# A change to a kernel

A Trainium2 kernel in Tile. Each change is traced through the code before it is run; then its result is given, and at the end why.

## The inputs

From the reference program:

~~~python
D_MODEL = 1024
BATCH = 1
SEQ = 2048
DEPTH = 1
D_MIX = 2 * D_MODEL
D_SSD = D_MIX // 2
SSD_HEAD_DIM = 64
SSD_HEADS = D_SSD // SSD_HEAD_DIM
SSD_GROUPS = 2
HEADS_PER_GROUP = SSD_HEADS // SSD_GROUPS
D_STATE = 128
SSD_CONV = 4
CHUNK = 128
D_XBC = D_SSD + 2 * SSD_GROUPS * D_STATE
D_CF = D_MIX - D_SSD
CF_KERNEL = 31
D_FF = 4 * D_MODEL
D_IN_PROJ = D_SSD + D_XBC + SSD_HEADS + 2 * D_CF
EPS = 1e-5
kernel_name = "hymba_style_ssd_conformer_hybrid"
_first_inputs = setup_inputs
_narrow_inputs = setup_inputs
~~~

The reference program's inputs, by name, type and shape:

~~~text
x: float32 [1, 2048, 1024]
c: float32 [1, 1024]
w_ada: float32 [1, 1024, 6144]
b_ada: float32 [1, 6144]
norm_mix_w: float32 [1, 1024]
w_in: float32 [1, 1024, 4624]
conv_ssd_w: float32 [1, 4, 1536]
conv_ssd_b: float32 [1, 1536]
dt_bias: float32 [1, 16]
a_log: float32 [1, 16]
d_skip: float32 [1, 16]
ssd_norm_w: float32 [1, 1024]
conv_cf_w: float32 [1, 31, 1024]
conv_cf_b: float32 [1, 1024]
cf_ln_w: float32 [1, 1024]
cf_ln_b: float32 [1, 1024]
w_out: float32 [1, 2048, 1024]
norm_mlp_w: float32 [1, 1024]
w_mlp1: float32 [1, 1024, 4096]
w_mlp2: float32 [1, 4096, 1024]
norm_final_w: float32 [1024]
~~~

## The kernel

This version passes the check below. Parts that the changes do not touch are left out, as marked.

~~~python
from contextlib import ExitStack, contextmanager
import concourse.bass as bass
import concourse.tile as tile
from concourse import mybir
from concourse.masks import make_identity, make_upper_triangular
from concourse._compat import with_exitstack
F32 = mybir.dt.float32
F32R = mybir.dt.float32r
AF = mybir.ActivationFunctionType
ALU = mybir.AluOpType
MULT, ADD, SUB, MAX, MIN = ALU.mult, ALU.add, ALU.subtract, ALU.max, ALU.min
P = 128
S = 2048
D = 1024
KT = D // P
HALF = 1024
Q = 512
CH = 128
H = 16
DS = 128
TAPS = 31
EPS = 1e-5
HP = 16
C_C = 0
C_BADA = 8
C_NMIX = C_BADA + 48
C_NMLP = C_NMIX + 8
C_SNW = C_NMLP + 8
C_LNW = C_SNW + 8
C_LNB = C_LNW + 8
C_CFB = C_LNB + 8
C_D = C_CFB + 8
C_SB = C_D + 8
C_SW = C_SB + 12
C_CFW = C_SW + 48
C_DTB = C_CFW + 8 * TAPS
C_AL = C_DTB + 16
C_NF = C_AL + 16
NV = C_NF + 8
@with_exitstack
def tile_layer(ctx, tc, x, w_ada, w_mod, vecs, w_in, w_dt, w_out, w1, w2, out):
    nc = tc.nc
    V, A, G, T = nc.vector, nc.scalar, nc.gpsimd, nc.tensor
    def pool(name, bufs, **kw):
        return ctx.enter_context(tc.tile_pool(name=name, bufs=bufs, **kw))
    cp = pool("cp", 1)
    mm = pool("mm", 5, space=bass.MemoryType.PSUM)
    sm = pool("sm", 2, space=bass.MemoryType.PSUM)
    bm = pool("bm", 1, space=bass.MemoryType.PSUM)
    dp = pool("dp", 1, space=bass.MemoryType.DRAM)
    count = [0]
    def nm(s):
        count[0] += 1
        return f"{s}{count[0]}"
    turns = {}
    def t_turn(tag, n, shape, dt=F32):
        i = turns.get(tag, 0)
        turns[tag] = i + 1
        return cp.tile(shape, dt, tag=f"{tag}{i % n}", name=nm(f"{tag}{i % n}_"))
    class Deal:
        def __init__(self, *ids):
            self.ids, self.n = ids, 0
        def __call__(self, dt=F32):
            self.n += 1
            i = self.ids[(self.n - 1) % len(self.ids)]
            return cp.tile([P, D], dt, tag=f"big{i}", name=nm(f"big{i}_"))
    def r2(t):
        return t.rearrange("p (a b) -> p a b", a=2)
    def t_tp(shape=None):
        t = t_turn("tp", 8, [P, D])
        return t if shape is None else t.rearrange("p (a b) -> p a b", a=shape)
    def t_at(tag, dt=F32):
        return cp.tile([P, D], dt, tag=tag, name=nm(f"{tag}_"))
    def t_sp(n=Q):
        return t_turn("sp", 3, [P, Q])[:, :n]
    def t_cu(shape):
        v = t_turn("cu", 2, [P, 2 * (HP + Q)])
        a, b = shape[1:]
        return v[:, : a * b].rearrange("p (a b) -> p a b", a=a)
    def t_ca(n=Q):
        return t_turn("ca", 5, [P, HP + Q])[:, :n]
    def t_cc():
        i = turns.get("cc", 0)
        turns["cc"] = i + 1
        tag = ("up0", "up1", "state", "cc")[i % 4]
        return cp.tile([P, Q], F32, tag=tag, name=nm(f"{tag}_"))
    def t_st(tag):
        return t_turn(tag, 2, [P, 4])
    def t_mm():
        return mm.tile([P, Q], F32, tag="mm", name=nm("mm"))
    def t_sm():
        return sm.tile([P, Q], F32, tag="sm", name=nm("sm"))
    def t_bm():
        return bm.tile([P, Q], F32, tag="bm", name=nm("bm"))
    def t_cp(shape, name, dt=F32):
        return cp.tile(shape, dt, tag=name, name=name)
    def t_dr(shape, name):
        return dp.tile(shape, F32, tag=name, name=name)
    @contextmanager
    def later(off=1000000):
        a = tc.cur_priority
        tc.cur_priority = a + off
        yield
        tc.cur_priority = a + 1
    @contextmanager
    def urgent():
        a = tc.cur_priority
        tc.cur_priority = 0
        yield
        tc.cur_priority = a + 1
    def f(ap):
        return ap.bitcast(F32)
    ident = t_cp([P, P], "ident")
    make_identity(nc, ident)
    tri = t_cp([P, P], "tri")
    make_upper_triangular(nc, tri, val=1.0, diag=True)
    ones = t_cp([P, P], "ones")
    G.memset(ones, 1.0)
    eps = t_cp([P, 1], "eps")
    G.memset(eps, EPS)
    vec = t_cp([P, NV], "vec")
    nc.sync.dma_start(vec, vecs)
    def col(base, j=0):
        return vec[:, base + j : base + j + 1]
    cs = t_cp([P, KT], "cs")
    A.activation(cs, vec[:, C_C : C_C + KT], AF.Silu)
    def ada_vec(i, half, dst):
        c0 = i * D + half * Q
        tmp = []
        def sums():
            acc = t_cu([P, 2, Q])[:, 0, :]
            tmp.append(acc)
            for k in range(KT):
                wt = t_ca()
                nc.gpsimd.dma_start(wt, w_ada[k * P : (k + 1) * P, c0 : c0 + Q])
                if k == 0:
                    V.tensor_scalar(acc, wt, cs[:, :1], None, MULT)
                else:
                    V.scalar_tensor_tensor(acc, wt, cs[:, k : k + 1], acc, MULT, ADD)
        def total():
            ps = t_sm()
            for j in range(4):
                T.matmul(ps[:, j : j + 1], lhsT=tmp[0][:, j * P : (j + 1) * P], rhs=ones[:, :1], start=True, stop=True)
            h = slice(half * 4, half * 4 + 4)
            V.tensor_tensor(dst[:, h], ps[:, :4], vec[:, C_BADA + c0 // P : C_BADA + c0 // P + 4], ADD)
        return sums, total
    def scale_of(dst, base, j=0, n=KT):
        d = dst[:, j : j + n]
        V.scalar_tensor_tensor(d, d, 1.0, vec[:, base + j : base + j + n], ADD, MULT)
    def rsqrt(src, n, dst, tmp_a, tmp_b):
        A.activation(tmp_a, src, AF.Sqrt, bias=eps, scale=1.0 / n)
        V.tensor_scalar(tmp_b, src, 1.0 / n, EPS, MULT, ADD)
        V.reciprocal(dst, tmp_a)
        V.tensor_tensor(tmp_a, dst, dst, MULT)
        V.tensor_tensor(tmp_a, tmp_a, tmp_b, MULT)
        V.tensor_scalar(tmp_a, tmp_a, -0.5, 1.5, MULT, ADD)
        V.tensor_tensor(dst, dst, tmp_a, MULT)
    def chan_rsqrt(sq, n, nt=4, ps_tile=None, pre=""):
        ps_tile = ps_tile or t_sm
        return bcast(rsqrt_rows(sq, n, nt, ps_tile, pre), nt, ps_tile)
    def rsqrt_rows(sq, n, nt=4, ps_tile=t_sm, pre=""):
        pc = ps_tile()
        for t in range(nt):
            T.matmul(pc[:, t : t + 1], lhsT=sq[:, t * P : (t + 1) * P], rhs=ones[:, :1], start=True, stop=True)
        rs = t_st(pre + "rs")
        rsqrt(pc[:, :nt], n, rs[:, :nt], t_st(pre + "ra")[:, :nt], t_st(pre + "rb")[:, :nt])
        return rs
    def bcast(rs, nt=4, ps_tile=t_sm):
        ps = ps_tile()
        for t in range(nt):
            T.matmul(ps[:, t * P : (t + 1) * P], lhsT=rs[:, t : t + 1].to_broadcast([P, P]), rhs=ident, start=True, stop=True)
        return ps
    def lead_rs(xs, sq):
        for k in range(KT):
            sq_add(sq, xs[k], k == 0)
        return rsqrt_rows(sq, D)
    def lead_h(src, k, dst):
        h = r2(dst)
        tmp = t_sp()
        A.activation(tmp, src, AF.Identity, scale=g_mix[:, k : k + 1], bias=s_mix[:, k : k + 1])
        A.activation(h[:, 0, :], tmp, AF.Copy)
        V.tensor_tensor(h[:, 1, :], tmp, f(h[:, 0, :]), SUB)
        return h
    def sq_add(sq, src, first):
        o = sq if first else t_sp()
        A.activation(o, src, AF.Square)
        if not first:
            V.tensor_tensor(sq, sq, o, ADD)
    def t_sq():
        return t_turn("sq", 1, [P, Q])
    pend = []
    def nop():
        pass
    def tick(n=1):
        for _ in range(min(n, len(pend))):
            pend.pop(0)()
    def norm_x(q, g, res):
        tmp = {}
        def load():
            res.extend(load_x(q))
            tmp["sq"] = t_sq()
            for k in range(KT):
                sq_add(tmp["sq"], res[k], k == 0)
        def rows():
            tmp["rs"] = rsqrt_rows(tmp["sq"], D)
        def scale():
            rs = bcast(tmp["rs"])
            for k in range(KT):
                V.scalar_tensor_tensor(res[k], res[k], g[:, k : k + 1], rs, MULT, MULT)
        return [load, rows, scale]
    def norm_h(src, sh, dst):
        h = r2(dst)
        A.activation(h[:, 0, :], src, AF.Identity, bias=sh)
        V.scalar_tensor_tensor(h[:, 1, :], src, sh, f(h[:, 0, :]), ADD, SUB)
        return h
    def t_wr():
        return t_turn("wr", 3, [P, D])
    def split_w(src, dst=None):
        raw = t_wr()
        nc.sync.dma_start(raw, src)
        hi, lo = dst or (t_turn("wh", 2, [P, D], F32R), t_turn("wl", 2, [P, D], F32R))
        with urgent():
            A.activation(hi, raw, AF.Copy)
            V.tensor_tensor(lo, raw, f(hi), SUB)
        return hi, lo
    def block_mm(ps, whl, acts, ks=range(KT)):
        hi, lo = whl
        for k in ks:
            a = acts[k]
            c = slice(k * P, (k + 1) * P)
            T.matmul(ps, lhsT=hi[:, c], rhs=a[:, 0, :], start=(k == 0), stop=False)
            T.matmul(ps, lhsT=hi[:, c], rhs=a[:, 1, :], start=False, stop=False)
            T.matmul(ps, lhsT=lo[:, c], rhs=a[:, 0, :], start=False, stop=(k == KT - 1))
    u_d = [t_dr([P, 2, HP + S // 2], f"u_d{t}") for t in range(KT)]
    v_d = [t_dr([P, KT, 4, 2, P], f"v_d{h}") for h in range(2)]
    m_d = [t_dr([P, 2 * KT, Q], f"m_d{q}") for q in range(4)]
    x2_d = [[t_dr([P, D], f"x2_d{h}_{t}") for t in range(KT)] for h in range(2)]
    hid_d = [[t_dr([P, D], f"hid_d{h}_{t}") for t in range(32)] for h in range(2)]
    p1_d = [[t_dr([P, Q], f"p1_d{h}_{e}") for e in range(8)] for h in range(2)]
    ac_d = [t_dr([P, P], f"ac_d{h}") for h in range(2)]
    def load_x(q):
        res = []
        for j in range(4):
            t = t_tp(2)
            nc.sync.dma_start(t, x[q, :, 2 * j : 2 * j + 2, :])
            res += [t[:, 0, :], t[:, 1, :]]
        return res
    g_mix = t_cp([P, KT], "g_mix")
    s_mix = t_cp([P, KT], "s_mix")
    x0 = load_x(0)
    sq1 = t_cu([P, 2, Q])[:, 0, :]
    dt_raw = t_turn("up", 2, [P, HP + Q])[:, :P].rearrange("p (k h) -> p k h", h=H)
    nc.sync.dma_start(dt_raw, w_dt)
    dt_w = t_cp([P, KT, 2 * H], "dt_w", F32R)
    A.activation(dt_w[:, :, :H], dt_raw, AF.Copy)
    V.tensor_tensor(dt_w[:, :, H:], dt_raw, f(dt_w[:, :, :H]), SUB)
    stk = t_cp([2 * H, H], "stk")
    V.tensor_tensor(stk, ident[: 2 * H, :H], ident[: 2 * H, H : 2 * H], ADD)
    def dt_mm(ps, acts, ks):
        for k in ks:
            a = acts[k]
            T.matmul(ps[: 2 * H], lhsT=dt_w[:, k, :], rhs=a[:, 0, :], start=(k == 0), stop=False)
            T.matmul(ps[: 2 * H], lhsT=dt_w[:, k, :], rhs=a[:, 1, :], start=False, stop=(k == KT - 1))
    a_neg = t_cp([P, H], "a_neg")
    A.activation(a_neg, vec[:, C_AL : C_AL + H], AF.Exp)
    V.tensor_scalar(a_neg, a_neg, -1.0, None, MULT)
    state = t_cp([P, 2, Q], "state")
    V.memset(state, 0.0)
    halo = t_cp([P, 12, 3], "halo")
    G.memset(halo, 0.0)
    zpad = t_cp([P, 2, HP], "zpad")
    G.memset(zpad, 0.0)
    for t in range(KT):
        nc.gpsimd.dma_start(u_d[t][:, :, :HP], zpad)
    hsum = t_cp([P, KT, 16], "hsum")
    cw3 = vec[:, C_CFW : C_CFW + KT * TAPS].rearrange("p (t k) -> p t k", k=TAPS)
    G.tensor_copy(hsum[:, :, 0:1], cw3[:, :, 0:1])
    cw4 = cw3[:, :, 1:TAPS].rearrange("p t (i two) -> p t i two", two=2)
    V.tensor_tensor(hsum[:, :, 1:16], cw4[:, :, :, 0], cw4[:, :, :, 1], ADD)
    def conv_cf(half, t):
        L = Q
        u = t_cu([P, 2, HP + L])
        nc.gpsimd.dma_start(u, u_d[t][:, :, half * L : half * L + HP + L])
        x0, x1 = u[:, 0, :], u[:, 1, :]
        def w(k):
            return col(C_CFW, t * TAPS + k)
# ... lines 287 to 292 left out
        c = t_ca()
        A.activation(c, s[:, HP : HP + L], AF.Identity, scale=hsum[:, t, 15:16], bias=col(C_CFB, t))
        for i in range(1, 16):
            V.scalar_tensor_tensor(a, x0[:, HP - i : HP - i + L], w(30 - 2 * i), a, MULT, ADD)
            if i < 15:
                V.scalar_tensor_tensor(b, x1[:, HP - 1 - i : HP - i + L], w(29 - 2 * i), b, MULT, ADD)
            V.scalar_tensor_tensor(c, s[:, HP - i : HP - i + L], hsum[:, t, 15 - i : 16 - i], c, MULT, ADD)
        V.tensor_tensor(c, c, b[:, 1 : L + 1], SUB)
        V.tensor_tensor(c, c, a, SUB)
        V.scalar_tensor_tensor(a, a, col(C_CFB, t), b[:, 0:L], ADD, ADD)
        nc.gpsimd.dma_start(v_d[half][:, t, :, 0, :], a.rearrange("p (i n) -> p i n", n=P))
        nc.gpsimd.dma_start(v_d[half][:, t, :, 1, :], c.rearrange("p (i n) -> p i n", n=P))
    def ln_cf(q, i):
        W = 256
        ts = slice(i * W, (i + 1) * W)
        vs = []
        for j in range(2):
            v = t_cu([P, 4, W])
            nc.gpsimd.dma_start(v, v_d[q // 2][:, 4 * j : 4 * j + 4, (q % 2) * 2 + i].rearrange("p k two n -> p k (two n)"))
            vs.append(v)
        yield
        sa = t_ca().rearrange("p (j w) -> p j w", w=W)
        V.tensor_tensor(sa, vs[0][:, 0:2, :], vs[0][:, 2:4, :], ADD)
        V.tensor_tensor(sa, sa, vs[1][:, 0:2, :], ADD)
        V.tensor_tensor(sa, sa, vs[1][:, 2:4, :], ADD)
        V.tensor_tensor(sa[:, 0, :], sa[:, 0, :], sa[:, 1, :], ADD)
        yield
        ps = t_bm()
        T.matmul(ps[:, :W], lhsT=ones, rhs=sa[:, 0, :], start=True, stop=True)
        mu = sa[:, 1, :]
        A.activation(mu, ps[:, :W], AF.Copy, scale=1.0 / D)
# ... lines 324 to 340 left out
    def ln_steps(half):
        for qq in range(2):
            for i in range(2):
                yield from ln_cf(half * 2 + qq, i)
    def rest_of_ada():
        st = [ada_vec(2 + i, half, dst) for i, dst in enumerate(mods) for half in range(2)]
        def step(n):
            if n:
                st[n - 1][1]()
            if n < 8:
                st[n][0]()
            else:
                scale_of(g_mlp, C_NMLP)
        return [lambda n=n: step(n) for n in range(9)]
    mods = [t_cp([P, KT], n) for n in ("gate1", "s_mlp", "g_mlp", "gate2")]
    gate1, s_mlp, g_mlp, gate2 = mods
    ln = [ln_steps(0), ln_steps(1)]
    ada = rest_of_ada()
    def ln_step(half):
        next(ln[half], None)
    def ids(*ranges):
        return Deal(*(i for a, n in ranges for i in range(a, a + n)))
    def plan_of(m0, m1, b, t2, t3, t4):
        slots = [i for r in (b, t2, t3, t4) for a, n in r for i in range(a, a + n)]
        return [ids(*m0), ids(*m1), ids(*b), ids(*t2), ids(*t3), ids(*t4), Deal(*slots[0:8:2], *slots[1:8:2], *slots[8:]),
                [f"big{i}" for i in slots[-2:]], [f"big{i}" for i in slots[-4:-2]]]
    plan = [
        plan_of([(0, 16)], [(16, 8), (0, 8)], [(8, 8)], [(24, 4)], [(16, 8)], [(0, 8)]),
        plan_of([(16, 12), (0, 4)], [(4, 8), (16, 8)], [(24, 4), (0, 4)], [(12, 4)], [(4, 8)], [(16, 8)]),
    ]
    def mix_prep(q, n, deal):
        k = n if q % 2 else (n + KT) % (2 * KT)
        r = t_wr().rearrange("p (a b) -> p a b", a=2)
        nc.sync.dma_start(r, m_d[q][:, k : k + 2, :])
        res = []
        for i in range(2):
            m = r2(deal(F32R))
            src, hi, lo = r[:, i, :], m[:, 0, :], m[:, 1, :]
            if k >= KT:
                src = src.rearrange("p (j two n) -> p j n two", j=2, two=2)
                hi, lo = (o.rearrange("p (j n two) -> p j n two", j=2, two=2) for o in (hi, lo))
            A.activation(hi, src, AF.Copy)
            V.tensor_tensor(lo, src, f(hi), SUB)
            res.append(m)
        return res
# ... lines 386 to 389 left out
    for half in range(2):
# ... lines 391 to 403 left out
            def mod_sum(sg):
                if sg in PE_STAGES:
                    return
                acc = accs[sg] = t_ca()
                for k in range(KT):
                    wt = wts[sg][k // 2][:, k % 2, :]
                    if k == 0:
                        V.tensor_scalar(acc, wt, cs[:, :1], None, MULT)
                    else:
                        V.scalar_tensor_tensor(acc, wt, cs[:, k : k + 1], acc, MULT, ADD)
            def mod_row(sg, ps, js):
                for k in (k for j in js for k in (2 * j, 2 * j + 1)):
                    T.matmul(ps[:1], lhsT=cs[:, k : k + 1], rhs=wts[sg][k // 2][:, k % 2, :], start=(k == 0), stop=(k == KT - 1))
# ... lines 417 to 475 left out
        for qq in range(2):
# ... lines 477 to 486 left out
        NH = 8 * H
        def hb16(ap):
            return ap[:, None, :].to_broadcast([P, 8, H])
# ... lines 490 to 512 left out
        ps = t_sm()
# ... lines 514 to 528 left out
        def proj(blk):
            whl = held[blk] if blk in pre else split_w(w_in[blk])
            r = list(pre.get(blk, []))
            for qq in range(len(r), 2):
                ps = t_mm()
                block_mm(ps, whl, hq[qq])
                r.append(ps)
            return r
# ... lines 537 to 549 left out
        def glu_mul(t, pa, pb):
            for qq in range(2):
                sg = t_sp()
                A.activation(sg, pb[qq], AF.Sigmoid)
                u = t_sp().rearrange("p (two i) -> p two i", two=2)
                V.tensor_tensor(u.rearrange("p two i -> p i two"), pa[qq].rearrange("p (i two) -> p i two", two=2), sg.rearrange("p (i two) -> p i two", two=2), MULT)
                o = HP + (half * 2 + qq) * (Q // 2)
                nc.sync.dma_start(u_d[t][:, :, o : o + Q // 2], u)
        def ssd_chunk(g, c, bc, xs):
# ... lines 559 to 563 left out
            E = t_tp(8)
# ... lines 565 to 587 left out
            def hb64(ap):
                return ap[:, c, hs].unsqueeze(2).to_broadcast([P, 8, 64])
# ... lines 590 to 607 left out
            for j in range(4):
                xv = xs[j][:, l0 : l0 + CH]
                V.scalar_tensor_tensor(xv, xv, col(C_D, g * 4 + j), ps4[:, j * P : (j + 1) * P], MULT, ADD)
        def gate_mul(j, qq, xs, acc, ps):
            v = xs[j][:, qq * Q : (qq + 1) * Q]
            z = t_sp()
            A.activation(z, ps, AF.Silu)
            V.tensor_tensor(v, v, z, MULT)
            sq_add(acc[qq], v, j == 0)
        def gate_norm(g, qq, xs, acc):
            tmp, md = {}, m_d[half * 2 + qq]
            def rows():
                tmp["rs"] = rsqrt_rows(acc[qq], Q, pre="g")
            def scale():
                tsl = slice(qq * Q, (qq + 1) * Q)
                rs = bcast(tmp["rs"])
                for j in range(4):
                    V.scalar_tensor_tensor(xs[j][:, tsl], xs[j][:, tsl], col(C_SNW, g * 4 + j), rs, MULT, MULT)
                    nc.sync.dma_start(md[:, g * 4 + j, :], xs[j][:, tsl])
            return [nop, rows, nop, scale]
        for g in range(2):
            end = g == 1
            def step(n=1):
                tick(n)
                if half == 1 and end:
                    ln_step(0)
                if ada:
                    ada.pop(0)()
# ... lines 636 to 693 left out
        with later():
            for t in range(KT):
                conv_cf(half, t)
    def mix_q(q, acts, x2, side, whl=None):
        qs = slice((q % 2) * Q, (q % 2) * Q + Q)
        sq = t_turn("ga", 2, [P, Q])
        n = 0
        ws = [w_out[m, pos if q % 2 else 1 - pos] for mg in (0, 4) for pos in range(2) for m in range(mg, mg + 4)]
# ... lines 702 to 727 left out
    def load_x2(half, qq):
        x2 = x2s[half]
        if not x2:
            x2 += [t_at(f"tp{m}") for m in range(KT)]
        for m in range(KT):
            nc.sync.dma_start(x2[m][:, qq * Q : (qq + 1) * Q], x[half * 2 + qq, :, m, :])
    KP = KT // 2
    def split(src, hi, lo):
        A.activation(hi, src, AF.Copy)
        V.tensor_tensor(lo, src, f(hi), SUB)
    def split_x(src, deal):
        t = r2(deal(F32R))
        split(src, t[:, 0, :], t[:, 1, :])
        return t
    def mix(half, m0):
        x2 = x2s[half]
        d_m1, d_b, d_t2, d_t3, d_t4 = plan[half][1:6]
        hx = {b: [None] * KP for b in ("b11", "b21", "b22", "t1", "t2", "t3", "t4")}
        tmp = {}
        qs = [slice(qq * Q, (qq + 1) * Q) for qq in range(2)]
        def rows(qq, sq):
            tmp["rs"] = rsqrt_rows(sq, D)
        def spread():
            tmp["b"] = t_sq()
            A.activation(tmp["b"], bcast(tmp["rs"]), AF.Copy)
        def normed(k, qq):
            t = x2[k][:, qs[qq]]
            V.scalar_tensor_tensor(t, t, g_mlp[:, k : k + 1], tmp["b"], MULT, MULT)
            A.activation(t, t, AF.Identity, bias=s_mlp[:, k : k + 1])
            return t
        def first(kp):
            for j, b in enumerate(("b11", "b21")):
                hx[b][kp] = split_x(normed(2 * kp + j, 0), d_b)
        m1 = []
        def side(n):
            tick()
            if half == 0:
                ln_step(0)
            if n in (6, 7, 8, 9, 12, 13, 14, 15):
                m1.extend(mix_prep(half * 2 + 1, len(m1), d_m1))
        def keep(q):
            for m in range(KT):
                nc.gpsimd.dma_start(x2_d[half][m][:, qs[q]], x2[m][:, qs[q]])
        sq = mix_q(half * 2, m0, x2, side)
        keep(0)
        pend.extend([nop, lambda sq=sq: rows(0, sq), nop, spread] + [lambda kp=kp: first(kp) for kp in range(KP)])
        sq = mix_q(half * 2 + 1, m1, x2, lambda n: tick())
        tick(len(pend))
        keep(1)
        def second():
            yield
            rows(1, sq)
            yield
            spread()
            yield
            h = lambda k, qq: x2[k][:, qs[qq]]
            for kp in range(KP):
                j0, j1 = 2 * kp, 2 * kp + 1
                normed(j0, 1)
                normed(j1, 1)
                V.tensor_tensor(h(j0, 0), h(j0, 1), h(j0, 0), SUB)
                t2 = t_sp()
                V.tensor_tensor(t2, h(j1, 1), h(j0, 0), ADD)
                hx["t2"][kp] = split_x(t2, d_t2)
                V.tensor_tensor(h(j1, 0), h(j1, 0), t2, SUB)
                V.tensor_tensor(h(j0, 1), h(j0, 1), h(j1, 1), ADD)
                yield
            for b, j, qq, d in (("t3", 0, 1, d_t3), ("t1", 0, 0, d_t3), ("t4", 1, 0, d_t4), ("b22", 1, 1, d_t4)):
                for kp in range(KP):
                    hx[b][kp] = split_x(h(2 * kp + j, qq), d)
                    if kp % 2:
                        yield
        return hx, second()
    SEQ = (("a11", "b11"), ("a12", "b21"), ("s2", "t2"), ("s3", "t3"), ("s1", "t1"), ("a22", "t4"), ("s4", "b22"))
    NU = 16
    NE = 8
    WC0 = (None, None, "wh0", "wl0", "wh1", "wl1", "wh0")
    WC = ("tp2", "tp3", "tp4", "wl1", "wh0", "wl0", "wh1")
    def t_raw(src, tag=None):
        t = t_at(tag) if tag else t_wr()
        nc.sync.dma_start(t, src)
        return t
    def w1_prep(sums0):
        x, y = r2(t_raw(w1[0])), r2(t_raw(w1[1]))
        for mp in range(NU):
            src = dict(a11=x[:, 1, :], a22=x[:, 0, :], a12=y[:, 1, :])
            for n in range(2 if mp < NE else 0, 7):
                if n == 2:
                    s, u = (r2(t_at(t)) for t in (("tp0", "tp1") if mp else sums0))
                    V.tensor_tensor(s, y[:, 0:1, :].to_broadcast([P, 2, Q]), x, SUB)
                    V.tensor_tensor(u[:, 0, :], x[:, 1, :], s[:, 0, :], SUB)
                    V.tensor_tensor(u[:, 1, :], y[:, 1, :], u[:, 0, :], SUB)
                    src.update(s1=s[:, 0, :], s3=s[:, 1, :], s2=u[:, 0, :], s4=u[:, 1, :])
                    if mp + 1 < NU:
                        x1 = r2(t_raw(w1[2 * mp + 2]))
                t = r2(t_at((WC if mp else WC0)[n], F32R))
                with urgent():
                    split(src[SEQ[n][0]], t[:, 0, :], t[:, 1, :])
                if n == 6 and mp + 1 < NU:
                    x, y = x1, r2(t_raw(w1[2 * mp + 3]))
                yield t
    def product(ps, t, xs, new):
        for kp in range(KP):
            k = slice(kp * P, (kp + 1) * P)
            hi, lo = t
            T.matmul(ps, lhsT=hi[:, k], rhs=xs[kp][:, 0, :], start=new and kp == 0, stop=False, skip_group_check=True)
            T.matmul(ps, lhsT=hi[:, k], rhs=xs[kp][:, 1, :], start=False, stop=False, skip_group_check=True)
            T.matmul(ps, lhsT=lo[:, k], rhs=xs[kp][:, 0, :], start=False, stop=kp == KP - 1, skip_group_check=True)
    def early(half, hx, second):
        slots = [("wh0", "wl0"), ("wh1", "wl1"), plan[half][8]]
        ws, pss = {}, {}
        def weights(e):
            raw = t_wr()
            nc.sync.dma_start(r2(raw), w1[2 * e : 2 * e + 2, :, Q:].rearrange("t p c -> p t c"))
            hi, lo = (t_at(t, F32R) for t in slots[e % 3])
            with urgent():
                split(raw, hi, lo)
            ws[e] = r2(hi), r2(lo)
        def one(e):
            pss[e] = t_mm()
            product(pss[e], [w[:, 0, :] for w in ws[e]], hx["b11"], True)
            t = t_cc()
            A.activation(t, pss[e], AF.Copy)
            nc.gpsimd.dma_start(p1_d[half][e], t)
            next(second)
        def two(e):
            product(pss[e], [w[:, 1, :] for w in ws[e]], hx["b21"], False)
            t = t_turn("ga", 2, [P, Q])
            A.activation(t, pss[e], AF.Relu)
            A.activation(t, t, AF.Square)
            nc.gpsimd.dma_start(hid_d[half][2 * e][:, :Q], t)
            if e + 3 < NE:
                weights(e + 3)
            if e < NE - 4:
                next(second)
        weights(0)
        weights(1)
        one(0)
        weights(2)
        for e in range(1, NE):
            one(e)
            two(e - 1)
        two(NE - 1)
    def up(half, hx, second, ahead):
        early(half, hx, second)
        prep = w1_prep(plan[half][7])
        ws = [next(prep), next(prep)]
        late = []
        c1s = {}
        def p1_load(mp):
            if mp < NE:
                c1s[mp] = t_cc()
                nc.sync.dma_start(c1s[mp], p1_d[half][mp])
        p1_load(0)
        for mp in range(NU):
            kept = c1s.get(mp)
            b1, b2, b3 = None, None, None
            c, outs = {}, []
            def act(i, l, src):
                if not outs:
                    outs.extend(t_at(f"tp{5 + (2 * mp + i) % 3}") for i in range(2))
                o = outs[i][:, l * Q : (l + 1) * Q]
                A.activation(o, src, AF.Relu)
                A.activation(o, o, AF.Square)
            def add(i, l, ps, other):
                t = t_sp()
                V.tensor_tensor(t, ps, other, ADD)
                if mp or n > 4:
                    act(i, l, t)
                else:
                    late.append(lambda: act(i, l, t))
            def copy(ps):
                t = t_cc()
                if kept is None:
                    A.activation(t, ps, AF.Copy)
                else:
                    V.tensor_tensor(t, ps, kept, ADD)
                return t
            for n, (_, b) in enumerate(SEQ):
                if n < 2 and mp < NE:
                    continue
                if b1 is None:
                    b1 = t_mm()
                if n == 1:
                    b3 = t_mm()
                if n == 3:
                    b2 = t_mm()
                ps = (b1, b3, b1, b2, b1, b2, b1)[n]
                t = ws.pop(0)
                product(ps, (t[:, 0, :], t[:, 1, :]), hx[b], n in ((2, 3) if mp < NE else (0, 1, 3)))
                if n == 0:
                    c["p1"] = copy(b1)
                elif n == 1:
                    add(0, 0, b3, c["p1"])
                elif n == 2:
                    c["u"] = copy(b1)
                elif n == 3:
                    c["p7"] = copy(b2)
                elif n == 4:
                    add(1, 1, b1, c["p7"])
                    p1_load(mp + 1)
                elif n == 5:
                    if mp == 0:
                        for _ in second:
                            pass
                        for a in late:
                            a()
                    add(1, 0, b2, c["u"])
                elif kept is None:
                    act(0, 1, b1)
                else:
                    add(0, 1, b1, kept)
                if mp == 0 and n < 5:
                    next(second)
                for _ in range(LEAD[n] if mp == 0 else 1):
                    if (t := next(prep, None)) is not None:
                        ws.append(t)
                if mp == NU - 1 and n:
                    next(ahead, None)
            nc.gpsimd.dma_start(hid_d[half][2 * mp][:, Q:] if mp < NE else hid_d[half][2 * mp], outs[0][:, Q:] if mp < NE else outs[0])
            nc.gpsimd.dma_start(hid_d[half][2 * mp + 1], outs[1])
    LEAD = (0, 0, 1, 1, 1, 3, 2)
    FB = 8
    NFB = 32 // FB
    def down_of(half):
        hid, acc = {}, []
        ring = plan[half][6]
        def load(kt, r):
            hi, lo = (ring(F32R) for _ in range(2))
            split(r, hi, lo)
            hid[kt] = hi, lo
        def ahead():
            w = t_raw(w2[0, 0])
            raw = [t_raw(hid_d[half][k], t) for k, t in enumerate((None, "tp0", "tp1", None))]
            first = [t_at(t, F32R) for t in ("tp2", "tp3")]
            split(w, *first)
            load(0, raw[0])
            load(1, raw[1])
            raw += [t_raw(hid_d[half][k]) for k in (4, 5)]
            yield
            load(2, raw[2])
            load(3, raw[3])
            raw += [t_raw(hid_d[half][k], t) for k, t in ((6, "tp0"), (7, "tp1"))]
            yield
            load(4, raw[4])
            load(5, raw[5])
            yield
            load(6, raw[6])
            load(7, raw[7])
            hid["w"] = first
            yield
        def down():
            return down_(half, hid, acc, lambda kt: load(kt, t_raw(hid_d[half][kt])))
        return ahead(), down
    def down_(half, hid, acc, load):
        nxt = []
        if half == 0:
            x2s[1] = acc
        def mms(ps, whl, kb, qq, ks):
            for k in ks:
                hi, lo = (t[:, qq * Q : (qq + 1) * Q] for t in hid[kb * FB + k])
                c = slice(k * P, (k + 1) * P)
                T.matmul(ps, lhsT=whl[0][:, c], rhs=hi, start=(k == 0), stop=False)
                T.matmul(ps, lhsT=whl[0][:, c], rhs=lo, start=False, stop=False)
                T.matmul(ps, lhsT=whl[1][:, c], rhs=hi, start=False, stop=(k == FB - 1))
        def evac(ps, m, qq):
            a = acc[m][:, qq * Q : (qq + 1) * Q]
            V.scalar_tensor_tensor(a, ps, gate2[:, m : m + 1], a, MULT, ADD)
        def final(qq, sq):
            tmp = {}
            tsl = slice(qq * Q, (qq + 1) * Q)
            def rows():
                tmp["rs"] = rsqrt_rows(sq, D)
            def spread():
                tmp["b"] = bcast(tmp["rs"])
                four(0)
            def four(m0):
                for m in range(m0, m0 + 4):
                    a = acc[m][:, tsl]
                    V.scalar_tensor_tensor(a, a, col(C_NF, m), tmp["b"], MULT, MULT)
                    nc.sync.dma_start(out[m * P : (m + 1) * P, (half * 2 + qq) * Q : (half * 2 + qq + 1) * Q], a)
            return [nop, rows, nop, spread, lambda: four(4)]
        for kb in range(NFB):
            if kb < NFB - 1:
                for m in range(KT):
                    if kb == 0:
                        acc.append(t_at(f"tp{(4, 7, 5, 6, 0, 1, 2, 3)[m]}"))
                        nc.sync.dma_start(acc[m], x2_d[half][m])
                    whl = split_w(w2[kb, m]) if kb + m else hid["w"]
                    pss = [t_mm(), t_mm()]
                    for ks in (range(5), range(5, FB)):
                        for qq in range(2):
                            mms(pss[qq], whl, kb, qq, ks)
                    for qq in range(2):
                        evac(pss[qq], m, qq)
                    if m < 6:
                        load((kb + 1) * FB + m)
                    if m == KT - 1:
                        load((kb + 1) * FB + 6)
                        load((kb + 1) * FB + 7)
                    if half == 0 and kb * KT + m > 3:
                        ln_step(1)
                continue
            for qq in range(2):
                sq = t_turn("ga", 2, [P, Q])
                tsl = slice(qq * Q, (qq + 1) * Q)
                for m in range(KT):
                    whl = split_w(w2[kb, m])
                    ps = t_mm()
                    mms(ps, whl, kb, qq, range(FB))
                    evac(ps, m, qq)
                    sq_add(sq, acc[m][:, tsl], m == 0)
                    tick()
                    if half == 0 and m % 2:
                        nxt += mix_prep(2, len(nxt), plan[1][0])
                pend.extend(final(qq, sq))
                if half == 0:
                    pend.append(lambda qq=qq: load_x2(1, qq))
        return nxt
    def prep4():
        for _ in range(2):
            m0.extend(mix_prep(0, len(m0), plan[0][0]))
    tick(2)
    pend[0:0] = [prep4]
    pend[3:3] = [prep4]
    for qq in range(2):
        load_x2(0, qq)
    for half in range(2):
        hs = mix(half, m0)
        ahead, down = down_of(half)
        up(half, *hs, ahead)
        m0 = down()
    tick(len(pend))
TC = {'auto_bufs': True}
OS = (D, S)
_INS = ["x", "w_ada", "w_mod", "vecs", "w_in", "w_dt", "w_out", "w1", "w2"]
def _layout(i):
    import numpy as np
    a = {k: np.asarray(v) for k, v in i.items()}
    def cols(v):
        return v.reshape(-1, P).T
    def taps(w, n):
        return w.reshape(w.shape[0], n, P).transpose(2, 1, 0).reshape(P, -1)
    def rep(v):
        return np.broadcast_to(v.reshape(1, -1), (P, v.size))
    vecs = np.concatenate(
        [
            cols(a["c"][0]), cols(a["b_ada"][0]), cols(a["norm_mix_w"][0]), cols(a["norm_mlp_w"][0]),
            cols(a["ssd_norm_w"][0]), cols(a["cf_ln_w"][0]), cols(a["cf_ln_b"][0]), cols(a["conv_cf_b"][0]),
            cols(np.repeat(a["d_skip"][0], 64)), cols(a["conv_ssd_b"][0]), taps(a["conv_ssd_w"][0], 12),
            taps(a["conv_cf_w"][0], KT), rep(a["dt_bias"][0]), rep(a["a_log"][0]),
            cols(a["norm_final_w"]),
        ],
        axis=1,
    )
    w = a["w_in"][0]
    w_ada = a["w_ada"][0]
    wcat = np.concatenate([w[:, :2560], w[:, 2576:]], axis=1)
    b1 = a["w_mlp1"][0].reshape(4, 2, P, 16, 2, P).transpose(3, 4, 1, 2, 0, 5).reshape(16, 2, 2, P, Q)
    w1 = np.stack([b1[:, 1, 1], b1[:, 0, 0], b1[:, 1, 0], b1[:, 0, 1]], axis=1)
    w1 = w1.reshape(16, 2, 2, P, Q).transpose(0, 1, 3, 2, 4)
    return {
        "x": a["x"][0].reshape(4, Q, KT, P).transpose(0, 3, 2, 1),
        "w_ada": w_ada,
        "w_mod": w_ada[:, : 2 * D].reshape(4, 2, P, 2, 4, 256).transpose(4, 0, 2, 1, 3, 5).reshape(4, 4, P, 2, Q),
        "vecs": vecs,
        "w_in": wcat.reshape(KT, P, 36, P).transpose(2, 1, 0, 3).reshape(36, P, D),
        "w_dt": w[:, 2560:2576].reshape(KT, P, H).transpose(1, 0, 2),
        "w_out": a["w_out"][0].reshape(2, KT, P, KT, P).transpose(3, 0, 2, 1, 4).reshape(KT, 2, P, D),
        "w1": w1.reshape(32, P, D),
        "w2": a["w_mlp2"][0].reshape(4, KT, P, KT, P).transpose(0, 3, 2, 1, 4).reshape(4, KT, P, D),
    }
def kernel(**inputs):
    import numpy as np
    import concourse.bacc as bacc
    from concourse.bass_utils import run_bass_kernel_spmd
    nc = bacc.Bacc("TRN2", target_bir_lowering=False, num_devices=1, dynamic_dma_scratch_size=4096)
    lay = _layout(inputs)
    arrays, args = {}, []
    for name in _INS:
        v = np.ascontiguousarray(lay[name])
        arrays[f"in_{name}_dram"] = v
        args.append(nc.dram_tensor(f"in_{name}_dram", v.shape, mybir.dt.from_np(v.dtype), kind="ExternalInput").ap())
    args.append(nc.dram_tensor("out_0_dram", OS, F32, kind="ExternalOutput").ap())
    with tile.TileContext(nc, **TC) as tc:
        tile_layer(tc, *args)
    r = run_bass_kernel_spmd(nc, [arrays], core_ids=[0])
    return np.ascontiguousarray(r.results[0]["out_0_dram"].T).reshape(1, S, D)
~~~

## The check

Each version is built for the chip and then run in the instruction-level simulator with its race detector on. The run must end, and the outputs must be finite and agree with the reference within bounds. A version can fail by a data race, a semaphore race, a deadlock, NaN or inf, wrong values, a read of memory that it has not written, or a refusal by the build. The simulator fills memory that was never written with NaN and refuses most reads of bytes that still belong to an earlier tile. Tile gives a tile its slot at its first write; tiles of one tag take their slots in the order in which the code first writes them, while other ready work may be reordered; a deadlock over slots is found when the kernel is built.

## Change 1, to the kernel above

~~~diff
--- before.py
+++ after.py
@@ -38,7 +38,7 @@
 C_NF = C_AL + 16
 NV = C_NF + 8
 @with_exitstack
-def tile_layer(ctx, tc, x, w_ada, w_mod, vecs, w_in, w_dt, w_out, w1, w2, out):
+def tile_layer(ctx, tc, x, w_ada, w_mod, vecs, w_in, w_dt, w_out, w1, w2, w2p, out):
     nc = tc.nc
     V, A, G, T = nc.vector, nc.scalar, nc.gpsimd, nc.tensor
     def pool(name, bufs, **kw):
@@ -110,15 +110,14 @@
         tc.cur_priority = a + 1
     def f(ap):
         return ap.bitcast(F32)
-    ident = t_cp([P, P], "ident")
+    const = t_cp([P, D], "const")
+    vec, ident, tri, ones, hsum = (const[:, a:b] for a, b in ((0, NV), (NV, NV + P), (NV + P, NV + 2 * P), (NV + 2 * P, NV + 3 * P), (NV + 3 * P, NV + 4 * P)))
+    hsum = hsum.rearrange("p (t k) -> p t k", k=16)
     make_identity(nc, ident)
-    tri = t_cp([P, P], "tri")
     make_upper_triangular(nc, tri, val=1.0, diag=True)
-    ones = t_cp([P, P], "ones")
     G.memset(ones, 1.0)
     eps = t_cp([P, 1], "eps")
     G.memset(eps, EPS)
-    vec = t_cp([P, NV], "vec")
     nc.sync.dma_start(vec, vecs)
     def col(base, j=0):
         return vec[:, base + j : base + j + 1]
@@ -213,8 +212,11 @@
         A.activation(h[:, 0, :], src, AF.Identity, bias=sh)
         V.scalar_tensor_tensor(h[:, 1, :], src, sh, f(h[:, 0, :]), ADD, SUB)
         return h
+    raws_at = ["wr0", "wr1", "wr2"]
     def t_wr():
-        return t_turn("wr", 3, [P, D])
+        i = turns.get("wr", 0)
+        turns["wr"] = i + 1
+        return t_at(raws_at[i % len(raws_at)])
     def split_w(src, dst=None):
         raw = t_wr()
         nc.sync.dma_start(raw, src)
@@ -236,6 +238,7 @@
     m_d = [t_dr([P, 2 * KT, Q], f"m_d{q}") for q in range(4)]
     x2_d = [[t_dr([P, D], f"x2_d{h}_{t}") for t in range(KT)] for h in range(2)]
     hid_d = [[t_dr([P, D], f"hid_d{h}_{t}") for t in range(32)] for h in range(2)]
+    op_d = [[t_dr([P, 4 * Q], f"op_d{b}_{n}") for n in range(7)] for b in range(3)]
     p1_d = [[t_dr([P, Q], f"p1_d{h}_{e}") for e in range(8)] for h in range(2)]
     ac_d = [t_dr([P, P], f"ac_d{h}") for h in range(2)]
     def load_x(q):
@@ -272,7 +275,6 @@
     G.memset(zpad, 0.0)
     for t in range(KT):
         nc.gpsimd.dma_start(u_d[t][:, :, :HP], zpad)
-    hsum = t_cp([P, KT, 16], "hsum")
     cw3 = vec[:, C_CFW : C_CFW + KT * TAPS].rearrange("p (t k) -> p t k", k=TAPS)
     G.tensor_copy(hsum[:, :, 0:1], cw3[:, :, 0:1])
     cw4 = cw3[:, :, 1:TAPS].rearrange("p t (i two) -> p t i two", two=2)
@@ -833,6 +835,27 @@
             T.matmul(ps, lhsT=hi[:, k], rhs=xs[kp][:, 0, :], start=new and kp == 0, stop=False, skip_group_check=True)
             T.matmul(ps, lhsT=hi[:, k], rhs=xs[kp][:, 1, :], start=False, stop=False, skip_group_check=True)
             T.matmul(ps, lhsT=lo[:, k], rhs=xs[kp][:, 0, :], start=False, stop=kp == KP - 1, skip_group_check=True)
+    def op_of(mp, n):
+        return op_d[mp // KP][n][:, mp % KP * Q : mp % KP * Q + Q]
+    def seven(half, mp):
+        return half == 1 and mp < 3 * KP
+    def b11_of(half, mp):
+        return op_of(mp, 0) if seven(half, mp) else hid_d[half][2 * mp][:, :Q]
+    def keep_ops(half, mp, outs):
+        if not seven(half, mp):
+            early = mp < NE
+            nc.gpsimd.dma_start(hid_d[half][2 * mp][:, Q:] if early else hid_d[half][2 * mp], outs[0][:, Q:] if early else outs[0])
+            nc.gpsimd.dma_start(hid_d[half][2 * mp + 1], outs[1])
+            return
+        b11, b12, b21, b22 = (o[:, l * Q : (l + 1) * Q] for o in outs for l in range(2))
+        t1, t2, t3, t4 = (t_turn("tt", 4, [P, Q]) for _ in range(4))
+        V.tensor_tensor(t1, b12, b11, SUB)
+        V.tensor_tensor(t2, b22, t1, ADD)
+        V.tensor_tensor(t3, b12, b22, ADD)
+        V.tensor_tensor(t4, b21, t2, SUB)
+        for n, t in enumerate((b11, b21, t2, t3, t1, t4, b22)):
+            if n or mp >= NE:
+                nc.gpsimd.dma_start(op_of(mp, n), t)
     def early(half, hx, second):
         slots = [("wh0", "wl0"), ("wh1", "wl1"), plan[half][8]]
         ws, pss = {}, {}
@@ -855,7 +878,7 @@
             t = t_turn("ga", 2, [P, Q])
             A.activation(t, pss[e], AF.Relu)
             A.activation(t, t, AF.Square)
-            nc.gpsimd.dma_start(hid_d[half][2 * e][:, :Q], t)
+            nc.gpsimd.dma_start(b11_of(half, e), t)
             if e + 3 < NE:
                 weights(e + 3)
             if e < NE - 4:
@@ -886,6 +909,8 @@
             def act(i, l, src):
                 if not outs:
                     outs.extend(t_at(f"tp{5 + (2 * mp + i) % 3}") for i in range(2))
+                    if mp < NE and seven(half, mp):
+                        nc.sync.dma_start(outs[0][:, :Q], b11_of(half, mp))
                 o = outs[i][:, l * Q : (l + 1) * Q]
                 A.activation(o, src, AF.Relu)
                 A.activation(o, o, AF.Square)
@@ -944,8 +969,7 @@
                         ws.append(t)
                 if mp == NU - 1 and n:
                     next(ahead, None)
-            nc.gpsimd.dma_start(hid_d[half][2 * mp][:, Q:] if mp < NE else hid_d[half][2 * mp], outs[0][:, Q:] if mp < NE else outs[0])
-            nc.gpsimd.dma_start(hid_d[half][2 * mp + 1], outs[1])
+            keep_ops(half, mp, outs)
     LEAD = (0, 0, 1, 1, 1, 3, 2)
     FB = 8
     NFB = 32 // FB
@@ -960,7 +984,9 @@
             w = t_raw(w2[0, 0])
             raw = [t_raw(hid_d[half][k], t) for k, t in enumerate((None, "tp0", "tp1", None))]
             first = [t_at(t, F32R) for t in ("tp2", "tp3")]
+            yield
             split(w, *first)
+            yield
             load(0, raw[0])
             load(1, raw[1])
             raw += [t_raw(hid_d[half][k]) for k in (4, 5)]
@@ -979,7 +1005,109 @@
         def down():
             return down_(half, hid, acc, lambda kt: load(kt, t_raw(hid_d[half][kt])))
         return ahead(), down
-    def down_(half, hid, acc, load):
+    def down7_of():
+        acc = [None] * KT
+        ops = [[None] * KP for _ in range(7)]
+        ring = plan[1][6]
+        prep = w2_prep()
+        ws = []
+        def op_raw(kb, n):
+            return [t_raw(op_d[kb][n][:, h * D : (h + 1) * D]) for h in range(2)]
+        def op_split(n, raws):
+            for kp in range(KP):
+                ops[n][kp] = split_x(r2(raws[kp // 2])[:, kp % 2, :], ring)
+        def ahead():
+            ws.extend((next(prep), next(prep)))
+            yield
+            raws = op_raw(0, 0)
+            yield
+            op_split(0, raws)
+            ws.append(next(prep))
+            raws = op_raw(0, 1)
+            yield
+            op_split(1, raws)
+            raws = op_raw(0, 2)
+            ws.append(next(prep))
+            yield
+            op_split(2, raws)
+            raws = op_raw(0, 3)
+            yield
+            op_split(3, raws)
+            yield
+        TO = ((0, 0), (0, 0), (1, 0), (1, 1), (1, 1), (1, 0), (0, 1))
+        def down():
+            hid = {}
+            def hid_load(hid, kt, r):
+                hi, lo = (ring(F32R) for _ in range(2))
+                split(r, hi, lo)
+                hid[kt] = hi, lo
+            for kb in range(3):
+                for g in range(2):
+                    b1, b2, b3 = [None] * 2, [None] * 2, [None] * 2
+                    raws = None
+                    for n in range(7):
+                        if kb == 0 and g == 0 and 4 <= n:
+                            op_split(n, op_raw(0, n))
+                        if g == 1:
+                            if kb < 2:
+                                raws = op_raw(kb + 1, n)
+                            elif n < 4:
+                                raws = [t_raw(hid_d[1][24 + 2 * n + i]) for i in range(2)]
+                        for l in range(2):
+                            mp = 2 * g + l
+                            if kb == 0 and n == 0:
+                                for m in (2 * mp, 2 * mp + 1):
+                                    acc[m] = t_at(f"tp{4 + m}" if m < 4 else ("cu0", "cu1", "state", "ac")[m - 4])
+                                    nc.sync.dma_start(acc[m], x2_d[1][m])
+                            if n == 0:
+                                b1[l] = t_mm()
+                            elif n == 1:
+                                b3[l] = t_mm()
+                            elif n == 3:
+                                b2[l] = t_mm()
+                            ps = (b1, b3, b1, b2, b1, b2, b1)[n][l]
+                            t = ws.pop(0)
+                            product(ps, (t[:, 0, :], t[:, 1, :]), ops[n], n in (0, 1, 3))
+                            i, qq = TO[n]
+                            m = 2 * mp + i
+                            a = acc[m][:, qq * Q : (qq + 1) * Q]
+                            V.scalar_tensor_tensor(a, ps, gate2[:, m : m + 1], a, MULT, ADD)
+                            if (t := next(prep, None)) is not None:
+                                ws.append(t)
+                        if g == 1:
+                            if kb < 2:
+                                op_split(n, raws)
+                            elif n < 4:
+                                for i in range(2):
+                                    hid_load(hid, 24 + 2 * n + i, raws[i])
+            return down_(1, hid, acc, None, 3)
+        return ahead(), down
+    def w2_prep():
+        cyc = 0
+        for kb in range(3):
+            for g in range(2):
+                src = []
+                for l in range(2):
+                    x = r2(t_raw(w2p[kb, 2 * g + l, 0], f"tp{l}"))
+                    src.append(dict(a22=x[:, 0, :], a11=x[:, 1, :]))
+                for l in range(2):
+                    y = r2(t_raw(w2p[kb, 2 * g + l, 1], f"tp{2 + l}"))
+                    src[l].update(a21=y[:, 0, :], a12=y[:, 1, :])
+                for n in range(7):
+                    for l in range(2):
+                        s = src[l]
+                        if n == 2:
+                            s["s1"] = t_turn("tt", 4, [P, Q])
+                            V.tensor_tensor(s["s1"], s["a21"], s["a22"], SUB)
+                            V.tensor_tensor(s["a21"], s["a21"], s["a11"], SUB)
+                            V.tensor_tensor(s["a11"], s["a11"], s["s1"], SUB)
+                            V.tensor_tensor(s["a12"], s["a12"], s["a11"], SUB)
+                        t = r2(t_at(("wx", "wl1", "wh0", "wl0", "wh1")[cyc % 5], F32R))
+                        cyc += 1
+                        with urgent():
+                            split(s[("a11", "a12", "a11", "a21", "s1", "a22", "a12")[n]], t[:, 0, :], t[:, 1, :])
+                        yield t
+    def down_(half, hid, acc, load, kb0=0):
         nxt = []
         if half == 0:
             x2s[1] = acc
@@ -1007,7 +1135,7 @@
                     V.scalar_tensor_tensor(a, a, col(C_NF, m), tmp["b"], MULT, MULT)
                     nc.sync.dma_start(out[m * P : (m + 1) * P, (half * 2 + qq) * Q : (half * 2 + qq + 1) * Q], a)
             return [nop, rows, nop, spread, lambda: four(4)]
-        for kb in range(NFB):
+        for kb in range(kb0, NFB):
             if kb < NFB - 1:
                 for m in range(KT):
                     if kb == 0:
@@ -1025,7 +1153,7 @@
                     if m == KT - 1:
                         load((kb + 1) * FB + 6)
                         load((kb + 1) * FB + 7)
-                    if half == 0 and kb * KT + m > 3:
+                    if half == 0 and kb * KT + m > 9:
                         ln_step(1)
                 continue
             for qq in range(2):
@@ -1038,6 +1166,8 @@
                     evac(ps, m, qq)
                     sq_add(sq, acc[m][:, tsl], m == 0)
                     tick()
+                    if half == 0:
+                        ln_step(1)
                     if half == 0 and m % 2:
                         nxt += mix_prep(2, len(nxt), plan[1][0])
                 pend.extend(final(qq, sq))
@@ -1054,13 +1184,13 @@
         load_x2(0, qq)
     for half in range(2):
         hs = mix(half, m0)
-        ahead, down = down_of(half)
+        ahead, down = down7_of() if half else down_of(half)
         up(half, *hs, ahead)
         m0 = down()
     tick(len(pend))
 TC = {'auto_bufs': True}
 OS = (D, S)
-_INS = ["x", "w_ada", "w_mod", "vecs", "w_in", "w_dt", "w_out", "w1", "w2"]
+_INS = ["x", "w_ada", "w_mod", "vecs", "w_in", "w_dt", "w_out", "w1", "w2", "w2p"]
 def _layout(i):
     import numpy as np
     a = {k: np.asarray(v) for k, v in i.items()}
@@ -1086,6 +1216,9 @@
     b1 = a["w_mlp1"][0].reshape(4, 2, P, 16, 2, P).transpose(3, 4, 1, 2, 0, 5).reshape(16, 2, 2, P, Q)
     w1 = np.stack([b1[:, 1, 1], b1[:, 0, 0], b1[:, 1, 0], b1[:, 0, 1]], axis=1)
     w1 = w1.reshape(16, 2, 2, P, Q).transpose(0, 1, 3, 2, 4)
+    b2 = a["w_mlp2"][0].reshape(4, 4, 2, P, 4, 2, P).transpose(0, 4, 5, 2, 3, 1, 6).reshape(4, 4, 2, 2, P, Q)
+    w2p = np.stack([b2[:, :, 1, 1], b2[:, :, 0, 0], b2[:, :, 1, 0], b2[:, :, 0, 1]], axis=2)
+    w2p = w2p.reshape(4, 4, 2, 2, P, Q).transpose(0, 1, 2, 4, 3, 5)
     return {
         "x": a["x"][0].reshape(4, Q, KT, P).transpose(0, 3, 2, 1),
         "w_ada": w_ada,
@@ -1096,6 +1229,7 @@
         "w_out": a["w_out"][0].reshape(2, KT, P, KT, P).transpose(3, 0, 2, 1, 4).reshape(KT, 2, P, D),
         "w1": w1.reshape(32, P, D),
         "w2": a["w_mlp2"][0].reshape(4, KT, P, KT, P).transpose(0, 3, 2, 1, 4).reshape(4, KT, P, D),
+        "w2p": w2p.reshape(4, 4, 2, P, D),
     }
 def kernel(**inputs):
     import numpy as np
~~~

### Trace

1. The diff in order.
 - Signature and `_INS` gain `w2p`, and `_layout` builds it with shape (4,4,2,P,D).
 - `ident`, `tri`, `ones`, `vec` and `hsum` become slices of one tile, tag `const`, [P,1024] F32.
 - `t_wr` goes through `t_at(raws_at[...])`, tags wr0 to wr2.
 - `op_d` adds 3x7 DRAM tiles [P,2048].
 - `op_of`, `seven`, `b11_of` and `keep_ops` are new, with tags tt0 to tt3 [P,512].
 - `early` and `act` redirect b11.
 - `down_of.ahead` gets two more yields.
 - `down7_of` and `w2_prep` are new: tags wx, wh0, wl0, wh1, wl1, wr0 to wr2, tt0 to tt3, tp0 to tp7, cu0, cu1, state and ac, plus the big ring and mm banks.
 - `down_` gets `kb0`, and the `ln_step(1)` calls move.

2. The const slices. C_NMIX=56, C_CFB=96, C_SB=112, C_SW=124, C_CFW=172, C_DTB=172+248=420, C_AL=436, C_NF=452, NV=460. The slices end at 460, 588, 716, 844 and 972, all inside 1024. `hsum` has 128 columns, seen as 8 by 16. Each slice has a writer: the two mask builders, `G.memset(ones, 1.0)`, the DMA of `vecs`, and the two hsum writes. Columns 972 to 1023 have no writer, and no printed slice reads them. `t_wr` keeps tags wr0 to wr2 and the shape.

3. The `ahead` count. At mp=15, `if mp == NU - 1 and n` calls `next` for n=1..6, six times. `down_of.ahead` now has six yields, and the sixth segment stores `hid["w"]`. `down7_of.ahead` also has six; the last one runs `op_split(3, raws)`. Operands 0 to 3 are ready before `down`, and 4 to 6 are made at kb=0, g=0 by `if kb == 0 and g == 0 and 4 <= n`.

4. Are the seven products in the right places? `w2p` stacks [1,1], [0,0], [1,0], [0,1] as x=(a22,a11), y=(a21,a12), and `src` reads them that way. At n=2: s1=a21-a22, a21 becomes s3=a21-a11, a11 becomes s2=a11-s1, a12 becomes s4=a12-s2. These are the formulas of `w1_prep`. On the other side t1=b12-b11, t2=b22+t1, t3=b12+b22, t4=b21-t2, as in `second`. The stored order b11,b21,t2,t3,t1,t4,b22 matches SEQ. `TO` sends P1 and a12*b21 to (0,0), U to (1,0), s3t3 to (1,1), U+s1t1 to (1,1), b2+a22t4 to (1,0) and the last to (0,1). `up` adds the same sums. The algebra holds.

5. Who writes `op_d` before it is read? For half 1, mp<8, slot n=0 is written in `early` through `b11_of(half, e)`; `keep_ops` skips it by `if n or mp >= NE`. For mp=8..11 all seven are written. `outs[0][:, :Q]` is filled by a DMA from `b11_of` before `keep_ops` reads b11. Blocks 0..2 are complete at mp=3, 7 and 11. kt 24..31 come from mp 12..15 through `hid_d`, and `down7_of` loads them with `24 + 2 * n + i`, n<4. The final `down_(1, hid, acc, None, 3)` enters only kb=3, which needs neither `load` nor `hid["w"]`.

6. PSUM: b1 takes two banks, b3 two, and b2 two at n=3, with mm at 5. b3 is last read at n=1, so the second b2 reuses a freed slot. `product` passes new at n in (0,1,3), so the later products accumulate into the same bank with the bits set, as the PSUM page of the Trainium skill allows for a synchronised mid-group read. Operands and engines are legal: matmul to PSUM, Vector with one PSUM input, DMA on SBUF and DRAM only.

7. Space: growth is large, since wx is 4096 bytes, tt0 to tt3 are 8192, and ac is now asked for at 4096. Does the total fit? The printed tags of pool cp before the change, in bytes per partition, are:
 - big0 to big27 (plan[0] names 0..15, 16..23 and 24..27, all dealt): 28*4096=114688.
 - tp0 to tp7: 32768, running 147456.
 - sp: 6144, running 153600.
 - cu: 2*4224=8448, running 162048.
 - ca: 5*2112=10560, running 172608.
 - up: 4224, running 176832.
 - state: 4096, running 180928.
 - cc: 2048, running 182976.
 - wr: 12288, running 195264.
 - wh and wl: 16384, running 211648.
 - ga: 4096, running 215744.
 - sq: 2048, running 217792.
 - ident, tri, ones, hsum: 2048; vec padded 1856; dt_w 1024; running 222720.
 - small tiles (stk, a_neg, halo, zpad, eps, cs, g_mix, s_mix, four mods): about 670.
 - six statistic tags times two at 32: 384. Total about 223780.

8. The limit: the SBUF page of the Trainium skill gives 224 KiB per partition active, 229376 bytes, less the descriptor scratch. `dynamic_dma_scratch_size=4096` suggests 225280 left. The old printed sum sits about 1500 bytes below that, which agrees with a passing kernel and a sum over tags, with the left-out lines' small tiles in the gap.

9. After the change: `const` 4096 replaces 3904, +192; wx +4096; tt +8192. 223780+12480=236260. Could a removal offset this? The diff deletes only the five constant tiles; sp, cu, ca, up, cc, ga and sq keep their users. Could tt or wx already exist in unseen lines? Either way their bytes belong to the new sum, and 236260 exceeds 229376, the whole physical partition, by about 6.9 KB. A larger `ac` can only add to it.

10. Could the slots overlap by lifetime instead? Each tag of a bufs=1 pool has its own slot, sized to its largest tile. What `auto_bufs` does is not shown, so some doubt stays; still, the old sum lying just under the limit speaks for plain addition.

11. The `ln_step(1)` move: half 0 now steps for kb*8+m from 10 to 23 (14 calls) plus 16 in the last block, 30 in all, against 20 before. `next(ln[half], None)` tolerates an exhausted generator. ln_cf is partly left out. The slot order of wx, wl1, wh0 between `w1_prep` and `w2_prep` follows the order of the code, and no cycle appears in the printed lines.

12. Weighing: data flow and algebra close. The slot total does not, and a build without room fails before any run. The forecast is a refusal for space in pool cp, with the unknown allocator option as the main chance of another result.

Verdict before the run: the build refuses it (chance of passing: 30 in 100).

### Result

The version passed the check. It also gave the right result on a Trainium2 chip.

## Why change 1 passed

A near version produced NaN or inf:

~~~text
NonfiniteError: m_d3_97 has 65536 nan elements, 50%
~~~

From that version to this one:

~~~diff
--- before.py
+++ after.py
@@ -1167,4 +1167,6 @@
                     sq_add(sq, acc[m][:, tsl], m == 0)
                     tick()
+                    if half == 0:
+                        ln_step(1)
                     if half == 0 and m % 2:
                         nxt += mix_prep(2, len(nxt), plan[1][0])
~~~

The sharpest risk is in the moved calls of `ln_step(1)`. In the printed lines only `down_` drives that generator, and it writes the conformer part of `m_d[2]` and `m_d[3]`, window by window. With `kb * KT + m > 9` and nothing in the last block, the near version made 14 calls (10 to 23); the kernel before the change made 20 (4 to 23).

The message fits a generator stopped early: 65536 elements, 50%, is half of a [128, 2, 512] load by `mix_prep`, so likely the last window, `ln_cf(3, 1)`, of 256 of the 512 tokens. DRAM never written reads as NaN. The added `if half == 0: ln_step(1)` in the kb=3 block gives 2*8 = 16 more calls, 30 in all, at least the 20 that sufficed before.

The earlier reader is safe too. `mix_prep(2, ...)` takes the conformer half first, by `(n + KT) % (2 * KT)`, from m=1 of that block, after 16 calls. The near run reports `m_d3` and not `m_d2`, so 14 calls were likely enough for the windows of q=2. The rule, that every window must be written before its load, comes from the code and the message. The chip gave the right result.

The trace in hindsight. Steps 7 to 9 went wrong. They added the printed tags of pool `cp` to 236260 bytes and held this against 229376, though the build accepted the kernel. The printed tags do add up to more than a partition. Thus the plain sum was not the footprint the builder used; `'auto_bufs': True` is not explained, so the mechanism stays open. Step 8 calibrated that sum on a margin of 1500 bytes. Step 9 then argued that `tt` or `wx` might already exist unseen, which would put the passing kernel over the limit too and undo that calibration. Step 10 named the doubt but still took the old sum's closeness to the limit as a sign of plain addition, which the accepted build contradicts, and step 12 drew its forecast of a refusal from that.

Step 11 counted 14, 16, 30 and 20 correctly, but tested only that `next(ln[half], None)` tolerates an exhausted generator. The danger is the opposite: too few calls leave `m_d[3]` unwritten, silently. It never followed the writes to the loads of `mix_prep`, though the counts 30 against 20 would have closed it for `m_d[3]`, whose loads come after all of these calls; the first load of `m_d[2]` comes after only 16.

To carry over. When a change moves or thins the calls that step a generator, count them against a count known to finish it, and check that each window is written before its first load. A tag sum over the limit is weak evidence where the pool's allocation option is unexplained.
